# A change to a kernel

A Trainium2 kernel in raw Bass. Each change is traced through the code before it is run; then its result is given, and at the end why.

## The inputs

From the reference program:

~~~python
D_MODEL = 2048
BATCH = 1
SEQ = 256
DEPTH = 1
HEAD_DIM = 128
N_HEADS_SB = (D_MODEL // HEAD_DIM) // 2
N_HEADS_DSA = (D_MODEL // HEAD_DIM) - N_HEADS_SB
SB_WIDTH = N_HEADS_SB * HEAD_DIM
DSA_WIDTH = N_HEADS_DSA * HEAD_DIM
IDX_HEADS = 16
IDX_DIM = 64
TOPK_MAX = 256
ROPE_THETA = 500000.0
ROPE_FRACTION = 4
D_FF = 5504
CONV_WIDTH = 3
Q_BLOCK = 128
EPS = 1e-6
NEG_BIG = -1e30
COL_SIZES = (
    SB_WIDTH, SB_WIDTH, SB_WIDTH,
    DSA_WIDTH, HEAD_DIM, HEAD_DIM,
    IDX_HEADS * IDX_DIM, IDX_DIM,
    IDX_HEADS,
)
IN_COLS = sum(COL_SIZES)
SPLIT_POINTS = tuple(int(v) for v in np.cumsum(COL_SIZES)[:-1])
_first_inputs = first_inputs
_narrow_inputs = first_inputs
DEPTH_2 = 2
CHUNK = 64
A_HEADS = 6
A_DIM = A_HEADS * HEAD_DIM
B_HEADS = 6
B_Q_LORA = 512
B_KV_LORA = 256
B_NOPE = 128
B_ROPE = 64
B_V = 128
B_DIM = B_HEADS * B_V
ROPE_THETA_2 = 10000.0
C_HEADS = 4
C_QK = 64
C_V = 2 * C_QK
C_DIM = C_HEADS * C_V
REL_BUCKETS = 32
REL_MAX_DIST = 128
def setup_inputs(seed=0):
    out = dict(first_inputs(seed))
    for name, value in second_inputs(seed + 1).items():
        if name != "x":
            out[name + "_2"] = value
    return out
def setup_inputs(seed=0):
    import zlib
    import numpy as np
    out = dict(_drawn_inputs(seed))
    spreads = {}
    factors = {'norm_g_2': 8.0,
     'b_forget_2': 4.833,
     'mla_q_norm_g_2': 8.0,
     'w_uq_2': 4.701,
     'mla_kv_norm_g_2': 8.0,
     'w_ukv_2': 3.452,
     'lambda_q1_2': 8.0,
     'lambda_k1_2': 8.0,
     'lambda_q2_2': 64.0,
     'lambda_k2_2': 64.0,
     'diff_subln_g_2': 8.0,
     'rel_bias_2': 2.907,
     'final_norm_g_2': 8.795}
    for name, (base, spread) in spreads.items():
        noise = np.random.default_rng([zlib.crc32(name.encode()), seed]).standard_normal(out[name].shape)
        drawn = base * np.exp(spread * noise) if base else spread * noise
        out[name] = __import__('jax').numpy.asarray(drawn.astype(out[name].dtype))
    for name, factor in factors.items():
        out[name] = (out[name] * factor).astype(out[name].dtype)
    return out
~~~

## The kernel

This version passes the check below. Parts that the changes do not touch are left out, as marked.

~~~python
from contextlib import ExitStack
import numpy as np
import concourse.bass as bass
from concourse import mybir
F32 = mybir.dt.float32
F32R = mybir.dt.float32r
I32 = mybir.dt.int32
ALU = mybir.AluOpType
ACT = mybir.ActivationFunctionType
AX = mybir.AxisListType
P = 128
T = 256
D = 2048
KT = D // P
HD = 128
EPS = 1e-6
# ... lines 17 to 20 left out
QSB, KSB, VSB, QDS, KDS, VDS, QIX, KIX, WIX = 0, 1024, 2048, 3072, 4096, 4224, 4352, 5376, 5440
# ... lines 22 to 68 left out
def build_program(nc, x, c, positions, w_ada, b_ada, norm1_g, w_in, sb_norm_g, dsa_norm_g, w_out, norm2_g,
# ... lines 70 to 76 left out
    with ctx:
        def sb(name, cols, dt=F32):
            return ctx.enter_context(nc.sbuf_tensor(name, [P, cols], dt))
        X = sb("X", 2 * D)
# ... lines 81 to 83 left out
        with nc.sbuf_tensor("BELOW", [P, LATENT[0]], F32), nc.sbuf_tensor("LATHI", [P, 1536], F32R) as LATHI, \
                nc.sbuf_tensor("BETWEEN", [P, LATENT[1] - LATENT[0] - 1536], F32), \
                nc.sbuf_tensor("LATLO", [P, 1536], F32R) as LATLO:
            pass
        BIG = sb("BIG", 2 * W2)
# ... lines 89 to 91 left out
        WK = sb("WK", 3072)
        KX = sb("KX", 256)
        CST = sb("CST", C_W)
        PV = sb("PV", V_W)
        MODC = sb("MODC", 96)
        BADA = sb("BADA", 96)
        SM = sb("SM", 388)
        PS = ctx.enter_context(nc.psum_tensor("PS", [P, 8, 512], F32))
        sems = {}
        def S(name):
            if name not in sems:
                sems[name] = ctx.enter_context(nc.semaphore(name))
            return sems[name]
# ... lines 105 to 114 left out
        Xv = X[:, :].rearrange("p (h d) -> p h d", h=2)
        XN = BIG[:, 0:2 * D].rearrange("p (h d) -> p h d", h=2)
# ... lines 117 to 126 left out
        ST = SM[:, 128:160]
        WCOL = SM[:, 160:176]
        NMX, SUMS, RINV = SM[:, 176:180], SM[:, 180:184], SM[:, 184:188]
# ... lines 130 to 133 left out
        STT_ = SM[:, 228:236]
        TR0 = SM[:, 236:384]
        OSC, R1 = SM[:, 384:386], SM[:, 386:388]
        CB = AD[:, 0:1024].rearrange("p (a k) -> p a k", a=4)
        QN = AD[:, 1024:2560].rearrange("p (i h x) -> p i h x", i=6, h=2)
        QR = AD[:, 2560:3328].rearrange("p (h w) -> p h w", h=2)
# ... lines 140 to 230 left out
        def keep_busy(pe, bank, n):
            for _ in range(n):
                pe.matmul(PS[:, bank, :], ident, CST[:, 0:512], start=True, stop=True)
# ... lines 234 to 236 left out
        def hi(act, gs, reg, per_slot, j, size):
# ... lines 238 to 242 left out
            act.activation(WHI[:, (q % HL) * GR:(q % HL) * GR + size], r, ACT.Copy).then_inc(S("hi_done"), 1)
# ... lines 244 to 276 left out
        def ada_load(sp, u, kt):
# ... lines 278 to 282 left out
            if ada_head(u):
                src = wada_v[:, kt, 0:4096].rearrange("p (v n) -> p v n", v=2)[:, :, 512 * u:512 * u + 512]
                dst = ada_slot(u, kt).rearrange("p (v n) -> p v n", v=2)
            else:
                dst = ada_slot(u, kt)
                src = wada_v[:, kt, u * 1024:u * 1024 + 1024] if isinstance(u, int) else \
                    wada_v[:, kt, bass.ds(u * 1024, 1024)]
            sp.dma_start(dst, src).then_inc(head_in[t % 12] if ada_head(u) else ada_in[kt % 4], 16)
# ... lines 291 to 316 left out
        def ada_reduce(pe, u, bank=7):
# ... lines 318 to 324 left out
        def ada_sum_out(dve, u, bank=7):
            dve.wait_ge(S("ada_sum"), u - 3)
            dve.tensor_copy(ada_acc(u)[:, 0:T], PS[:, bank, 0:T]).then_inc(S("ada_sum_out"), 1)
        def ada_sum_turn(pe, u, bank=7):
            pe.wait_ge(S("ada_sum_out"), u - 3)
# ... lines 330 to 355 left out
        def ada_out(dve, u, bank=7):
            dve.wait_ge(S("ada_red"), u + 1)
            if ada_head(u):
                src = PS[:, 7, T:2 * T].rearrange("p (i v j z) -> p v j i z", i=2, v=2, j=2)
                for v in range(2):
                    mod, b = (t[:, 16 * v + 4 * u:16 * v + 4 * u + 4].rearrange("p (j i) -> p j i", i=2) for t in (MODC, BADA))
                    op = dve.tensor_tensor(mod, src[:, v, :, :, 0], b, ALU.add)
            else:
                src = PS[:, bank, T:2 * T].rearrange("p (i j z) -> p j i z", i=2, j=4)
                mod, b = (t[:, 8 * u:8 * u + 8].rearrange("p (j i) -> p j i", i=2) for t in (MODC, BADA))
                op = dve.tensor_tensor(mod, src[:, :, :, 0], b, ALU.add)
# ... lines 367 to 374 left out
        def chunk_sp(sp, ph, it, par, n=None, ada=None):
            n = n or ph.n
            for s in range(ph.spc):
# ... lines 378 to 380 left out
                src = ph.w[s * 4 * P:s * 4 * P + rows, :].rearrange("(k p) n -> p k n", p=P)
                rs, sem = raw_slot(gs), raw_in[gs % RAW]
                if not ph.gates:
                    cs = it * (2 * ph.n) + par * ph.n
                    sl = slice(cs, cs + n) if isinstance(cs, int) else bass.ds(cs, n)
                    dst = rs[:, 0:(rows // P) * n].rearrange("p (k n) -> p k n", n=n)
                    sp.dma_start(dst, src[:, :, sl]).then_inc(sem, 16)
                else:
                    dst = rs[:, 0:4 * n].rearrange("p (k v n) -> p k v n", v=2, n=n // 2)
                    for v in range(2):
                        cs = it * ph.n + (par * (ph.n // 2) + v * DFF)
                        sl = slice(cs, cs + n // 2) if isinstance(cs, int) else bass.ds(cs, n // 2)
                        sp.dma_start(dst[:, :, v, :], src[:, :, sl]).then_inc(sem, 16)
                if ada is not None:
# ... lines 395 to 403 left out
        def chunk_dve(dve, ph, it, par, n=None, before=None, ada=None):
            for s in range(ph.spc):
# ... lines 406 to 410 left out
                if ada is not None:
                    for kt in ada_kts(ada[1], par * 4 + s):
                        ada_mac(dve, ada[0], kt)
                    if par == 1 and ada[1] == 3 and s == 2:
                        ada_sum_out(dve, ada[0])
                    if par == 1 and ada[1] == 3 and s == 3:
                        ada_out(dve, ada[0])
        def before_of(it, par):
# ... lines 419 to 425 stand in the diff
            kn, o = min(4, pc.kts), 0
            src = pc.w[s * 4 * P:(s * 4 + kn) * P, :].rearrange("(k p) n -> p k n", p=P)
            dst = raw_slot(gs)[:, 0:kn * pc.n].rearrange("p (k n) -> p k n", n=pc.n)
            for c0, n in pc.cols:
                sp.dma_start(dst[:, :, o:o + n], src[:, :, c0:c0 + n]).then_inc(raw_in[gs % RAW], 16)
# ... lines 431 to 438 left out
        def head_pe(pe, q):
            c, s = HEAD[q // 2]
            gi, n = 2 * s + q % 2, 496
            pe.wait_ge(S("h_lo"), gi + 1)
# ... lines 443 to 450 left out
        def first_out(act, pc, count):
            act.wait_ge(S("mm_done"), count)
            for m in range(2):
                bank, o = PS[:, 2 * (pc.cn % 2 if pc.cn > 2 else pc.cn) + m, :], 0
                for i, (c0, n) in enumerate(pc.cols):
                    if pc.tt:
                        op = act.activation(tiles(B1, c0 + 2 * m * P, P, 2),
                                            bank.rearrange("p (j h x) -> p j h x", j=2, h=2), ACT.Copy)
                    else:
                        op = act.activation(B1[:, m, c0:c0 + n], bank[:, o:o + n], ACT.Copy)
# ... lines 461 to 471 left out
        def loads_out(i):
            at = [3] * 4 + [min(t + 7, 31) for t in MAC_OUT[:-4]]
            return [IN_MACS + k for k, t in enumerate(at) if t == i]
        def head_mac(dve, q):
            for m, t in enumerate(MAC_AT):
# ... lines 477 to 499 left out
        LATH, LATL = (t[:, :].rearrange("p (k t) -> p k t", t=T) for t in (LATHI, LATLO))
# ... lines 501 to 515 left out
        def piece_pe(pe, pc, after, stat=None):
            b, n = pc.cn % 2, pc.n
            hh, hl = (LATH, LATL) if pc.kts < 16 else (HHv, HLv)
            for gi in range(2 * pc.spc):
# ... lines 520 to 523 left out
                if stat is not None:
                    pe.wait_ge(S("h_lo"), stat + (pc.kt0 + gi * pc.kg) // 2 + 1)
                parts = []
                for k in range(pc.kg):
                    kt, o = pc.kt0 + gi * pc.kg + k, (q % HL) * GR + k * n
                    for t in range(pc.tt):
                        w = slice(o + t * P, o + (t + 1) * P)
# ... lines 531 to 540 left out
        def piece_out(eng, who, pc):
# ... lines 542 to 548 left out
            for m in range(2) if both else (0,) if who == "act" else (1,):
                src, dst = bank_out(pc, m)
# ... lines 551 to 555 left out
                elif pc.kind == "gate":
                    eng.activation(dst, src, ACT.Silu, scale=OSC[:, m:m + 1]).then_inc(done, 1)
                elif who == "act":
                    eng.activation(dst, src, ACT.Copy, scale=OSC[:, m:m + 1] if pc.kind == "x" else 1.0).then_inc(done, 1)
                elif pc.kind == "x":
                    eng.tensor_scalar(dst, src, OSC[:, m:m + 1], None, ALU.mult).then_inc(done, 1)
                else:
                    eng.tensor_copy(dst, src).then_inc(done, 1)
# ... lines 564 to 566 left out
        def bank_out(pc, m):
# ... lines 568 to 577 left out
            dst = (QR if pc.kind == "q" else B2)[:, :, pc.rest:pc.rest + n]
# ... lines 579 to 589 left out
        def block2_input(eng, who, l, first=None, second=None, beside=None, stat=None, lat_stat=None):
# ... lines 591 to 620 left out
        def out2_start(eng, who, l, tally, chain=None):
            g0 = place[f"w_out_2{l}"][0]
            st0 = tally.at("st")
            def split(i):
                if who == "act":
# ... lines 626 to 628 left out
                    eng.activation(HHR[:, i, :], merged2(i), ACT.Copy).then_inc(S("st_hi"), 1)
# ... lines 630 to 648 left out
        def half_load(sp, gs, j, src):
            if j == 0:
                ge(sp, S("lo_done"), 2 * (gs - 3))
            sp.dma_start(raw_slot(gs)[:, j * GR:(j + 1) * GR], src).then_inc(raw_in[gs % RAW], 16)
        def down_load(sp, i):
            half_load(sp, place["w_down"][0] + i // 2, i % 2, w_down[0][i * P:(i + 1) * P, 0:GR])
        def kout(eng, who, name, w, kts, src, tally, macs=None, wait=None, beside=None, second=None,
# ... lines 656 to 664 left out
            for i in range(2 * kts):
# ... lines 666 to 674 left out
                elif who == "act":
                    if split and i not in split_ahead:
# ... lines 677 to 679 left out
                        eng.activation(sth[:, r, :], src(kt), ACT.Copy).then_inc(S("st_hi"), 1)
                    if i not in ahead:
                        weight_hi(i)
                elif who == "dve":
                    if split and i not in split_ahead:
# ... lines 685 to 687 left out
                        eng.tensor_tensor(stl[:, r, :], src(kt), sth[:, r, :].bitcast(F32), ALU.subtract)\
# ... lines 689 to 714 left out
                if macs:
# ... lines 716 to 718 left out
                    elif who == "dve":
                        for k, t in enumerate(macs):
# ... lines 721 to 739 left out
        def last_two(pe, q, parts):
            def terms(k, t, last):
# ... lines 742 to 744 left out
                return pe.matmul(o, lh, wl, start=False, stop=last)
# ... lines 746 to 756 left out
        def last_four(pe, q, parts, rows):
# ... lines 758 to 770 left out
            for t in (1, 3):
                for k in range(4):
                    mm = terms(k, t)
                    if t == 3:
                        mm.then_inc(S("mm_done"), 1)
# ... lines 776 to 782 stand in the diff
                    eng.wait_ge(S("tile_done"), tally.add("td"))
                else:
                    eng.wait_ge(S("mm_done"), q_end)
            for t in range(4):
                i, n2, h = 4 * c + t, t // 2, t % 2
                col = c * 1024 + n2 * 512
                xs = Xv[:, h, col:col + 512]
                ps = PS[:, 4 * c + t, :]
                k = tally.add("add")
                if not gated:
                    if who == "dve":
                        product_done(t)
                        eng.tensor_tensor(xs, ps, xs, ALU.add).then_inc(S("x_add"), 1)
                    continue
                tmp = WK[:, (i % 4) * 512:(i % 4 + 1) * 512]
                g = tally.add("gated")
                own = own_last and t == 3
                if who == "dve":
                    if between and t == 2:
                        between(eng)
                    product_done(t)
                    if i >= 4:
                        eng.wait_ge(S("x_add"), k - 4)
                    eng.wait_ge(S("gr_row"), rows)
# ... lines 807 to 820 stand in the diff
            for step in range(3):
                chain(dve.tensor_tensor(t, y, y, ALU.mult))
                chain(dve.scalar_tensor_tensor(t, t, -0.5, ms, ALU.mult, ALU.mult))
                if step < 2:
                    chain(dve.scalar_tensor_tensor(y, t, 1.5, y, ALU.add, ALU.mult))
            dve.scalar_tensor_tensor(r, t, 1.5, y, ALU.add, ALU.mult).then_inc(S("rm_r"), 1)
        def rms(eng, who, parts, widths, tally, chain=None):
            n = len(parts)
            sq = tally.add("rm_sq", n)
            k = tally.add("rm")
            s, ms, y, r, t = ST[:, 0:n], ST[:, 8:8 + n], ST[:, 16:16 + n], ST[:, 24:24 + n], STT_[:, 0:n]
            if who == "act":
                for i, (src, junk) in enumerate(parts):
                    eng.activation(junk, src, ACT.Square, accum_out=ST[:, i:i + 1]).then_inc(S("rm_sq"), 1)
            elif who == "dve":
                eng.wait_ge(S("rm_sq"), sq)
                i = 0
                while i < n:
                    j = i
                    while j < n and widths[j] == widths[i]:
                        j += 1
                    op = eng.tensor_scalar(ms[:, i:j], s[:, i:j], 1.0 / widths[i], EPS, ALU.mult, ALU.add)
                    i = j
                chain(op)
# ... lines 845 to 852 stand in the diff
                               accum_out=ST[:, 2 * n + h:2 * n + h + 1]).then_inc(S("rm_sq"), 1)
        def xn_junk(n, h):
            return XN[:, h, n * 512:(n + 1) * 512]
        def b1_junk(n, h):
            return B1[:, h, QSB + n * 512:QSB + (n + 1) * 512]
        def rms_x(eng, who, x0, tally, chain=None):
            sq = tally.add("rm_sq", 8)
# ... lines 860 to 871 stand in the diff
        FG = WK[:, 0:D]
        def last_x(h, n):
            return Xv[:, h, n * 512:(n + 1) * 512]
        def final_gain(dve, h, n, sq, tally):
            dve.wait_ge(S("rm_sq"), sq)
            tally.add("x_g")
            dve.tensor_tensor(last_x(h, n), last_x(h, n), FG[:, n * 512:(n + 1) * 512], ALU.mult).then_inc(S("x_g"), 1)
        def final_tail(eng, who, tally, chain=None):
            td, sq, rm, x0 = tally.at("td"), tally.at("rm_sq"), tally.at("rm"), 28
            q_end = 2 * place["w_out_21"][0] + 32
            def square(h, n, k):
                eng.wait_ge(S("x_add"), x0 + k)
                eng.activation(xn_junk(n, h), last_x(h, n), ACT.Square, accum_out=ST[:, 2 * n + h:2 * n + h + 1])\
                   .then_inc(S("rm_sq"), 1)
            def add(h, n):
                eng.tensor_tensor(last_x(h, n), PS[:, 2 * n + h, :], last_x(h, n), ALU.add).then_inc(S("x_add"), 1)
            def root(h):
                col = lambda c: ST[:, c + h:c + h + 1]
                total, ms, half, y, t = col(10), col(12), col(14), col(16), col(18)
                chain(eng.scalar_tensor_tensor(total, col(8), col(4), col(6), ALU.add, ALU.add))
                eng.tensor_scalar(half, total, -0.5 / D, -0.5 * EPS, ALU.mult, ALU.add)
                chain(eng.tensor_scalar(ms, total, 1.0 / D, EPS, ALU.mult, ALU.add))
                chain(eng.tensor_scalar(y.bitcast(I32), ms.bitcast(I32), -0.5, RSQRT_SEED, ALU.mult, ALU.add))
# ... lines 895 to 900 left out
            def scaled_gain(h, n):
                eng.scalar_tensor_tensor(last_x(h, n), last_x(h, n), ST[:, 24 + h:25 + h], FG[:, n * 512:(n + 1) * 512],
                                         ALU.mult, ALU.mult).then_inc(S("y_dve"), 1)
            def scaled(h, a, b):
                eng.activation(Xv[:, h, a:b], Xv[:, h, a:b], ACT.Copy, scale=ST[:, 24 + h:25 + h])\
                   .then_inc(S("y_act"), 1)
            if who == "dve":
                chain(eng.tensor_tensor(ST[:, 8:10], ST[:, 0:2], ST[:, 2:4], ALU.add))
# ... lines 909 to 913 left out
                eng.wait_ge(S("rm_sq"), sq + 2)
# ... lines 915 to 921 left out
                eng.wait_ge(S("rm_sq"), sq + 4)
                root(1)
                scaled_gain(1, 3)
                eng.tensor_scalar(last_x(1, 2), last_x(1, 2), ST[:, 25:26], None, ALU.mult).then_inc(S("y_dve"), 1)
# ... lines 926 to 936 left out
        def prep_norm(eng, who, tally, chain=None, x0=None, before_scale=None):
            if x0 is None:
                k = rms(eng, who, [(Xv[:, h, :], XN[:, h, :]) for h in range(2)], [D, D], tally, chain)
            else:
                k = rms_x(eng, who, x0, tally, chain)
            tally.add("xn", 2)
            if before_scale:
# ... lines 944 to 954 stand in the diff
        def prep_w_in(who, tally):
            def go(eng, kp):
                if who == "pe":
                    if kp < 7:
                        ge(eng, S("h_dve"), kp)
                    else:
                        eng.wait_ge(S("ada_out"), 4)
                turn_split(eng, who, kp, tally, lambda j, h: XN[:, h, (2 * kp + j) * P:(2 * kp + j + 1) * P],
                           lambda kt: SCOL[:, kt:kt + 1], lambda kt: MODC[:, kt:kt + 1], 6 if kp < 7 else 7)
# ... lines 964 to 970 stand in the diff
            x0 = 8 + 8 * l
            def go(eng, kp):
                if who == "pe":
                    eng.wait_ge(S("x_add"), x0 + 2 * (kp // 2 + 1))
# ... lines 975 to 978 left out
                turn_split(eng, who, kp, tally, lambda j, h: Xv[:, h, (2 * kp + j) * P:(2 * kp + j + 1) * P],
                           scale, None, X_BANKS[kp], TAIL[:, 0:1024])
# ... lines 981 to 990 left out
        def late_x(who, prep, add=None):
            at = {"pe": {1: (4,), 2: (5, 6), 3: (7,)}, "dve": {3: (4,), 4: (5,), 5: (6,), 6: (7,)},
                  "act": {4: (4,), 5: (5,), 6: (6,), 7: (7,)}}[who]
            hooks = {gi: (lambda e, kps=kps: [prep(e, kp) for kp in kps]) for gi, kps in at.items()}
# ... lines 995 to 1001 stand in the diff
            if who == "pe":
                if bank is None:
                    ge(eng, S("h_dve"), t0 - 3)
                for j in range(2):
                    for h in range(2):
                        mm = eng.transpose(pb[:, (2 * j + h) * P:(2 * j + h + 1) * P], src(j, h), ident)
                mm.then_inc(S("h_tr"), 1)
                return
            f = (WK if ft is None else ft)[:, (t0 % 2) * 512:(t0 % 2 + 1) * 512]
            hh, hl = dst or (HH[:, kp * 512:(kp + 1) * 512], HLO[:, kp * 512:(kp + 1) * 512])
            if who == "dve":
                eng.wait_ge(S("h_tr"), t0 + 1)
# ... lines 1014 to 1024 stand in the diff
                eng.wait_ge(S("h_act"), t0 + 1)
                eng.tensor_tensor(hl, f, hh.bitcast(F32), ALU.subtract).then_inc(S("h_lo"), 1)
        def input_norm(who, l, tally, chain=None):
            def stats(eng):
                if who == "act" and l == 0:
                    eng.wait_ge(S("x_add"), 16)
                if who == "act" and l == 1:
                    eng.wait_ge(S("x_add"), 24)
                rms(eng, who, [(Xv[:, h, :], XN[:, h, :]) for h in range(2)], [D, D], tally, chain)
                if who == "dve":
                    chain(eng.tensor_copy(R1, ST[:, 24:26]))
            def final_norm(eng, h):
                eng.wait_ge(S("fin_in"), 16)
                eng.scalar_tensor_tensor(Xv[:, h, :], Xv[:, h, :], R1[:, h:h + 1], AD[:, 1024:1024 + D],
                                         ALU.mult, ALU.mult).then_inc(S("x_fin"), 1)
            def again(eng):
                if who == "act":
                    eng.wait_ge(S("x_fin"), 2)
                rms(eng, who, [(Xv[:, h, :], XN[:, h, :]) for h in range(2)], [D, D], tally, chain)
            def signal_scale(eng):
                op = eng.tensor_tensor(OSC, R1, ST[:, 24:26], ALU.mult) if l == 0 else eng.tensor_copy(OSC, R1)
# ... lines 1046 to 1074 left out
        def turn(eng, who, jobs, tally, bank=None):
            for src, dst, nj, scale in jobs:
                m = tally.at("tr")
                tally.add("tr")
                b = 4 + m % 4 if bank is None else bank
                mine = who == ("act" if m % 2 == 0 else "dve")
                if who == "pe":
                    if bank is None:
# ... lines 1083 to 1086 left out
                    for j in range(nj):
                        for h in range(2):
                            mm = eng.transpose(PS[:, b, (2 * j + h) * P:(2 * j + h + 1) * P], src(j, h), ident)
                    mm.then_inc(S("tr_full"), 1)
                elif mine:
                    eng.wait_ge(S("tr_full"), m + 1)
                    pb = PS[:, b, 0:nj * T].rearrange("p (j h x) -> p j h x", j=nj, h=2)
                    if scale is None:
                        if who == "act":
                            op = eng.activation(dst, pb, ACT.Copy)
                        else:
                            op = eng.tensor_copy(dst, pb)
                    else:
                        for j in range(nj):
                            if who == "act":
                                op = eng.activation(dst[:, j], pb[:, j], ACT.Copy, scale=scale[j])
                            else:
                                op = eng.tensor_scalar(dst[:, j], pb[:, j], scale[j], None, ALU.mult)
# ... lines 1105 to 1118 left out
        def softmax_steps(eng, who, jobs, tally, chain=None, banks=None):
# ... lines 1120 to 1173 left out
            def dve_logits(i):
# ... lines 1175 to 1179 left out
                for hf in range(2):
                    eng.tensor_tensor_reduce(blk(LG[b], hf), blk(scores(job, m), hf), job["mask"](hf, b),
                                             -job["scale"], 3e38, ALU.add, ALU.min,
                                             NMX[:, 2 * b + hf:2 * b + hf + 1]).then_inc(S("sm_lg"), 1)
            def act_exp(i):
# ... lines 1185 to 1188 left out
                for hf in range(2):
                    eng.wait_ge(S("sm_lg"), 2 * m + hf + 1)
                    eng.activation(blk(PR[b], hf), blk(LG[b], hf), ACT.Exp, bias=NMX[:, 2 * b + hf:2 * b + hf + 1],
                                   scale=-1.0, accum_out=SUMS[:, 2 * b + hf:2 * b + hf + 1]).then_inc(S("sm_p"), 1)
            def act_pt(i):
# ... lines 1194 to 1199 left out
                eng.activation(PT[u % 2], bank(1)[:, 0:384], ACT.Copy).then_inc(S("sm_pt_out"), 1)
# ... lines 1201 to 1237 left out
        def rope(eng, chain, view, start, heads, pitch, off, half, cos, sin, tmp):
# ... lines 1239 to 1242 left out
            t = [tmp[:, i * n:(i + 1) * n].rearrange("p (h a x) -> p h a x", h=2, a=heads) for i in range(4)]
# ... lines 1244 to 1261 left out
        def up_pe(pe, it, par, nt, stat=None, after=None, ada=None):
            cn = it * 2 + par
            for s in range(up.spc):
                gs, reg = slot_of(up, it, par, s)
                for j in range(2):
# ... lines 1267 to 1274 stand in the diff
                    pe.wait_ge(S("hi_done"), reg * 2 + (q + 1))
# ... lines 1276 to 1281 stand in the diff
                    if hi_first:
                        pe.wait_ge(S("h_lo"), stat + 1)
                        for k, t in tiles_:
                            pe.matmul(ffn_tile(par, t), WHI[:, wt[k, t]], HLv[:, k, :], start=False, stop=False)
# ... lines 1286 to 1293 left out
                    if ada is not None and par == 1 and ada[1] == 3 and gi == 3:
                        ada_reduce(pe, ada[0])
                    if ada is not None and par == 1 and ada[1] == 3 and gi == 5:
# ... lines 1297 to 1300 left out
        def ffn_act_tap2(act, it, par, nt):
# ... lines 1302 to 1305 left out
            for t in range(2 * nt):
                op = act.activation(T1[:, t, :], ffn_tile(par, t), ACT.Identity, scale=ffn_w(3, t, nt),
                                    bias=ffn_w(0, t, nt))
# ... lines 1309 to 1324 left out
        def ffn_dve_gate(dve, cn, nt):
            n = nt * T
            dve.wait_ge(S("ff_silu"), cn + 1)
            o = slice(cn * 2 * T, cn * 2 * T + n) if isinstance(cn, int) else bass.ds(cn * (2 * T), n)
            dve.tensor_tensor(BIG[:, o], WK[:, n:2 * n], EG[:, 0:n], ALU.mult).then_inc(S("ff_out"), 1)
        def ffn_pool_taps(pool, cn, nt):
            f = slice(2 * cn, 2 * cn + nt) if isinstance(cn, int) else bass.ds(cn * 2, nt)
# ... lines 1332 to 1338 left out
        def gate_row_out(eng, who, z):
# ... lines 1340 to 1344 left out
            elif who == "act":
                eng.wait_ge(S("gr_turn"), z + 1)
                eng.activation(GTMP, PS[0:KT, 7 - z, 0:P], ACT.Copy).then_inc(S("gr_tmp"), 1)
# ... lines 1348 to 1351 left out
        def gate_row_in(sp, z, c, dst):
            row = gate_dram[z].ap().rearrange("(c k) p -> c (k p)", c=2)[c:c + 1, :]
            sp.dma_start(dst, row.broadcast_to((P, 1024))).then_inc(S("gr_row"), 16)
# ... lines 1355 to 1359 left out
        def run_up(eng, who, prep, stat=None, tally=None):
            def pair(it, pars, ada=None, stat=None, gate=False):
                for par in pars:
# ... lines 1363 to 1365 left out
                    pit, ppar = before_of(it, par)
                    pc = None if first else (it * 2 + (par - 1))
                    if who == "sp":
                        chunk_sp(eng, up, it, par, n, ada)
# ... lines 1370 to 1376 stand in the diff
                              first_hooks(who, prep, 4) if first else {0: lambda e: gate_row_out(e, who, 1)} if gate and par else None,
                              ada)
                        if isinstance(it, int) and 1 <= cn <= 3:
                            idle_turns(eng, 6)
# ... lines 1381 to 1386 left out
                            prep(eng, kp)
                    elif who == "act":
                        chunk_act(eng, up, it, par, n, {
                            4: lambda e: (gate_row_out(e, who, 1) if gate and par else None,
# ... lines 1391 to 1396 stand in the diff
                           .then_inc(S("h_lo"), 1)
                        up_lo(eng, 1)
                        for q in range(2, 8):
                            prep(eng, q)
# ... lines 1401 to 1406 left out
                    elif who == "pool" and first:
                        tally.add("ts")
                        eng.wait_ge(S("h_lo"), stat + 1)
# ... lines 1410 to 1413 left out
            pair(0, (0, 1), stat=stat)
# ... lines 1415 to 1435 left out
        HF, LF = SPARE[:, 0:2 * D], SPARE[:, 2 * D:4 * D]
# ... lines 1437 to 1498 left out
        def sb_exp_act(act, hp):
# ... lines 1500 to 1502 left out
            act.activation(SBE[hp], SBE[hp], ACT.Exp, scale=-1.0).then_inc(S("sb_exp"), 1)
        def sb_ln_act(act, hp):
            act.wait_ge(S("sb_exp"), hp + 1)
            act.activation(SBE[hp], SBE[hp], ACT.Ln, bias=1.0).then_inc(S("sb_l"), 1)
# ... lines 1507 to 1525 left out
        def ds_norm(eng, who, tally, chain=None):
# ... lines 1527 to 1555 left out
        SC = TAIL1[:, 2150:2534]
        MD, SCW = WK[:, 2304:2688], WK[:, 2688:3072]
# ... lines 1558 to 1572 left out
        def ix_act(act, gi):
            act.wait_ge(S("ix_mm"), gi + 1)
            ge(act, S("ix_used"), gi - 1)
            act.activation(RL[:, gi % 2, :].rearrange("p (a n) -> p a n", a=2), PS[:, 4:6, :], ACT.Relu,
                           scale=1.0 / 32).then_inc(S("ix_relu"), 1)
# ... lines 1578 to 1597 left out
        def topk_step(dve, chain, k):
# ... lines 1599 to 1603 left out
            elif k <= TOPK // 8:
                src = SC if k == 1 else SCW
# ... lines 1606 to 1632 left out
        def turn1(eng, who, k):
            src, dst, nj = turn_jobs1()[k]
# ... lines 1635 to 1665 left out
        def block1_beside(eng, who, tally, chain=None):
# ... lines 1667 to 1722 left out
        def norm_turn(eng, who, k):
# ... lines 1724 to 1729 left out
            elif who == ("act" if k % 2 == 0 else "dve"):
                eng.wait_ge(S("m1_full"), k + 1)
                pb = PS[:, 4 + k, :].rearrange("p (j h x) -> p j h x", j=2, h=2)
                for j in range(2):
                    dst, sc = tiles(B1, KSB + 2 * k * P, P, 2)[:, j], PV[:, V_SB + 2 * k + j:V_SB + 2 * k + j + 1]
# ... lines 1735 to 1753 left out
        def stick_breaking_rest(eng, who, tally, chain=None):
# ... lines 1755 to 1874 left out
        def forget_step(eng, who, l):
# ... lines 1876 to 1881 left out
            def act_ln():
# ... lines 1883 to 1885 left out
                eng.activation(fa, fa, ACT.Exp, scale=-1.0).then_inc(S("fx_steps"), 1)
                eng.wait_ge(S("fx_steps"), 2 * l + 2)
                eng.activation(fa, fa, ACT.Ln, bias=1.0).then_inc(S("fx_ln"), 1)
# ... lines 1889 to 1905 left out
            def act_rows():
                eng.wait_ge(S("cum_turn"), l + 1)
                eng.activation(CTMP, PS[0:12, 6, P:T], ACT.Copy).then_inc(S("cum_tmp"), 1)
# ... lines 1909 to 1917 left out
        def block2_beside(eng, who, l, tally, chain=None):
# ... lines 1919 to 1984 left out
        def block2_tail(eng, who, l, tally, chain=None):
# ... lines 1986 to 2009 left out
        def latent_split(eng, who, l, kp, tally):
# ... lines 2011 to 2013 left out
            turn_split(eng, who, kp, tally, lambda j, h: b2(h, col(2 * kp + j)), sc, None,
                       dst=tuple(t[:, kp * 512:(kp + 1) * 512] for t in (LATHI, LATLO)))
        def latent_norm(eng, part, l, tally, chain=None):
# ... lines 2017 to 2035 left out
        def diff_stats(eng, who, l, tally, chain=None):
# ... lines 2037 to 2052 left out
        def _(sp):
            ty = Tally()
            sp.dma_start(TR0[:, 0:16], c.rearrange("a (p k) -> p (a k)", p=P)).then_inc(S("c_in"), 16)
            for u in range(4):
                for kt in range(KT):
                    ada_load(sp, u, kt)
                    if u == 0 and kt in (1, 4):
                        h = kt // 4
                        sp.dma_start(Xv[:, h, :], x[0, h * P:(h + 1) * P, :]).then_inc(S("x_in"), 16)
# ... lines 2062 to 2101 left out
            for h, o, by_act, by_dve in ((0, 0, 1, 0), (0, 1024, 2, 1), (1, 1024, 2, 3), (1, 0, 3, 3)):
                sp.wait_ge(S("y_act"), by_act)
                ge(sp, S("y_dve"), by_dve)
                sp.dma_start(out[0, h * P:(h + 1) * P, o:o + 1024], Xv[:, h, o:o + 1024]).then_inc(S("y_out"), 16)
            sp.wait_ge(S("y_out"), 64)
        @block.scalar
        def _(act):
# ... lines 2109 to 2111 left out
            act.activation(TR0[:, 32:48], TR0[:, 0:16], ACT.Exp, scale=-1.0).then_inc(S("c_exp"), 1)
# ... lines 2113 to 2170 left out
            for l in range(2):
# ... lines 2172 to 2176 left out
                kout(act, "act", f"w_out_2{l}", w_out_2[l], 16, merged2, ty, beside=early_x("act", 1, prep, None) if l == 0
                     else lambda e, kt: (rms_x_squares(e, 24, 0, xn_junk), ty.add("rm_sq", 4)) if kt == 8 else None,
# ... lines 2179 to 2183 left out
        def _(dve):
# ... lines 2185 to 2272 left out
            def add_out(e, kt):
                if kt == 1:
                    kout_add(e, "dve", "w_out", 16, 0, ty, True, GROW1, 32)
                if kt == 6:
                    ada_sum_out(e, 8, 1)
                if kt == 8:
                    ada_out(e, 8, 1)
# ... lines 2280 to 2286 stand in the diff
               .then_inc(S("scol"), 1)
            dve.wait_ge(S("scol"), 5)
            dve.wait_ge(S("x_add"), 8)
            prep_norm(dve, "dve", ty, chain, x0=0)
            run_up(dve, "dve", prep_turn("dve", lambda kt: SCOL[:, kt:kt + 1], lambda kt: MODC[:, 48 + kt:49 + kt], ty),
                   stat=ty.at("ts"))
# ... lines 2293 to 2297 left out
            def gains(i):
                if i == 0:
                    dve.wait_ge(S("fin_in"), 32)
                final_gain(dve, i % 2, i // 2, ty.add("rm_sq"), ty)
# ... lines 2302 to 2313 left out
        def _(pool):
# ... lines 2315 to 2320 left out
            for z in range(2):
                kout_add(pool, "pool", "w_out", 16, z, ty, True, own_last=z == 1)
            run_up(pool, "pool", prep, stat=ty.at("ts"), tally=ty)
# ... lines 2324 to 2345 left out
        def _(pe):
# ... lines 2347 to 2350 left out
            rows = BIG[:, 2 * D:2 * D + 6 * P].rearrange("p (t x) -> p t x", t=6)
# ... lines 2352 to 2356 left out
            normed(pe, 2)
# ... lines 2358 to 2396 left out
                    ada_reduce(e, 8, 1)
                if kt == 6:
                    ada_sum_turn(e, 8, 1)
            kout(pe, "pe", "w_out", w_out[0], 16, None, ty, beside=reduce_8, order=W_OUT_ORDER,
# ... lines 2401 to 2407 stand in the diff
            run_up(pe, "pe", prep_turn("pe", None, None, ty), stat=ty.at("ts"))
            keep_busy(pe, 7, 5)
            pe.wait_ge(S("ff_conv"), UPN)
            stat = ty.at("ts")
            prep = prep_x("pe", 0, None, ty)
            kout(pe, "pe", "w_down", w_down[0], FT, None, ty, beside=early_x("pe", 0, prep, None))
            for l in range(2):
                base = ty.at("ts") + 4
                block2_input(pe, "pe", l, first=late_x("pe", prep), second=input_norm("pe", l, ty),
                             beside=block2_beside(pe, "pe", l, ty), stat=stat, lat_stat=lambda base=base: base)
                stat = ty.at("ts")
# ... lines 2419 to 2427 left out
def kernel(**inputs):
# ... lines 2429 to 2436 left out
    args["out"] = nc.dram_tensor("out", (1, T, D), F32, kind="ExternalOutput").ap()
# ... lines 2438 to 2440 left out
~~~

## The check

Each version is built for the chip and then run in the instruction-level simulator with its race detector on. The run must end, and the outputs must be finite and agree with the reference within bounds. A version can fail by a data race, a semaphore race, a deadlock, NaN or inf, wrong values, a read of memory that it has not written, or a refusal by the build. The simulator fills memory that was never written with NaN and refuses most reads of bytes that still belong to an earlier tile.

## Change 1, to the kernel above

~~~diff
--- before.py
+++ after.py
@@ -419,7 +419,8 @@
             return (it, 0) if par == 1 else (it - 1, 1)
         def first_hooks(who, prep, lead=3):
             if who == "pe":
-                return {gi: (lambda e, kp=gi + lead: prep(e, kp)) for gi in range(8 - lead)}
+                return {gi: (lambda e, kp=gi + lead: (normed(e, 5) if kp == lead else None, prep(e, kp)))
+                        for gi in range(8 - lead)}
             return {gi: (lambda e, kp=gi: prep(e, kp)) for gi in range(8)}
         def slot_sp(sp, pc, gs, s):
             ge(sp, S("lo_done"), 2 * (gs - 3))
@@ -776,7 +777,7 @@
                 if t == 1:
                     mm.then_inc(S("tile_done"), 1)
         def kout_add(eng, who, name, kts, c, tally, gated, gate_row=None, rows=64, own_last=False, between=None,
-                     before_own=None):
+                     after_own=None):
             q_end = 2 * place[name][0] + (c + 1) * kts
             def product_done(t):
                 if c == 1 and t < 3:
@@ -807,14 +808,13 @@
                     row = gate_row[c][:, n2 * 512:(n2 + 1) * 512]
                     eng.tensor_tensor(tmp, ps, row, ALU.mult).then_inc(S("x_gated"), 1)
                     if own:
-                        if before_own:
-                            before_own(eng)
                         eng.wait_ge(S("x_gated"), g)
-                        eng.wait_ge(S("x_add"), k - 1)
-                        eng.tensor_tensor(xs, xs, tmp, ALU.add).then_inc(S("x_add"), 1)
+                        eng.tensor_tensor(xs, xs, tmp, ALU.add).then_inc(S("x_own"), 1)
+                        if after_own:
+                            after_own(eng)
                 elif who == "pool" and not own:
                     eng.wait_ge(S("x_gated"), g)
-                    eng.tensor_tensor(xs, xs, tmp, ALU.add).then_inc(S("x_add"), 1)
+                    eng.tensor_tensor(xs, xs, tmp, ALU.add).then_inc(S("x_add"), 2 if own_last and t == 2 else 1)
         RSQRT_SEED = 1597463007.0
         def rsqrt(dve, r, y, t, ms, chain):
             chain(dve.tensor_scalar(y.bitcast(I32), ms.bitcast(I32), -0.5, RSQRT_SEED, ALU.mult, ALU.add))
@@ -845,8 +845,12 @@
                 rsqrt(eng, r, y, t, ms, chain)
                 eng.wait_ge(S("rm_r"), k)
             return k
-        def rms_x_squares(act, x0, c, junk):
-            for i in range(4 * c, 4 * c + 4):
+        def own_square(dve):
+            dve.wait_ge(S("x_own"), 1)
+            dve.tensor_tensor_reduce(xn_junk(3, 1), Xv[:, 1, 1536:2048], Xv[:, 1, 1536:2048], 1.0, 0.0, ALU.mult, ALU.add,
+                                     ST[:, 7:8]).then_inc(S("rm_sq"), 1)
+        def rms_x_squares(act, x0, c, junk, last=None):
+            for i in range(4 * c, last or 4 * c + 4):
                 n, h = i // 2, i % 2
                 act.wait_ge(S("x_add"), x0 + i + 1)
                 act.activation(junk(n, h), Xv[:, h, n * 512:(n + 1) * 512], ACT.Square,
@@ -860,12 +864,11 @@
             k = tally.add("rm")
             ms, y, r, t = ST[:, 8:10], ST[:, 16:18], ST[:, 24:26], STT_[:, 0:2]
             if who == "act":
-                rms_x_squares(eng, x0, 1, xn_junk)
+                rms_x_squares(eng, x0, 1, xn_junk, 7)
             elif who == "dve":
                 eng.wait_ge(S("rm_sq"), sq)
-                chain(eng.tensor_tensor(ST[:, 0:4], ST[:, 0:4], ST[:, 4:8], ALU.add))
-                chain(eng.tensor_tensor(ST[:, 0:2], ST[:, 0:2], ST[:, 2:4], ALU.add))
-                chain(eng.tensor_scalar(ms, ST[:, 0:2], 1.0 / D, EPS, ALU.mult, ALU.add))
+                chain(eng.tensor_reduce(R1, ST[:, 0:8].rearrange("p (n h) -> p h n", h=2), AX.X, ALU.add))
+                chain(eng.tensor_scalar(ms, R1, 1.0 / D, EPS, ALU.mult, ALU.add))
                 rsqrt(eng, r, y, t, ms, chain)
                 eng.wait_ge(S("rm_r"), k)
             return k
@@ -944,11 +947,16 @@
                 before_scale(eng)
             if who == "act":
                 eng.wait_ge(S("rm_r"), k)
-            for sl in (slice(0, 512), slice(512, D)):
+            for i, sl in enumerate((slice(0, 512), slice(512, D)) if x0 is None else
+                                   (slice(0, 256), slice(256, 1024), slice(1024, D))):
+                if who == "dve" and i == 2:
+                    break
                 if who == "act":
                     eng.activation(XN[:, 0, sl], Xv[:, 0, sl], ACT.Copy, scale=ST[:, 24:25]).then_inc(S("xn_act"), 1)
                 elif who == "dve":
                     eng.tensor_scalar(XN[:, 1, sl], Xv[:, 1, sl], ST[:, 25:26], None, ALU.mult).then_inc(S("xn_dve"), 1)
+        def last_scaled(dve):
+            dve.tensor_scalar(XN[:, 1, 1024:D], Xv[:, 1, 1024:D], ST[:, 25:26], None, ALU.mult).then_inc(S("xn_dve"), 1)
         def normed(pe, n):
             pe.wait_ge(S("xn_act"), n)
             pe.wait_ge(S("xn_dve"), n)
@@ -964,7 +972,8 @@
             return go
         def prep_turn(who, scale, bias, tally):
             return lambda eng, kp: turn_split(eng, who, kp, tally, lambda j, h: XN[:, h, (2 * kp + j) * P:
-                                                                                  (2 * kp + j + 1) * P], scale, bias)
+                                                                                  (2 * kp + j + 1) * P], scale, bias,
+                                              halves=kp == 0)
         X_BANKS = [0, 1, 0, 1, 4, 5, 6, 7]
         assert all(place[f"w_in_2{l}"][1] % 2 == 1 for l in range(2))
         def prep_x(who, l, scale, tally):
@@ -995,7 +1004,7 @@
             if who == "dve":
                 hooks[2] = add
             return hooks
-        def turn_split(eng, who, kp, tally, src, scale, bias, bank=None, ft=None, dst=None):
+        def turn_split(eng, who, kp, tally, src, scale, bias, bank=None, ft=None, dst=None, halves=False):
             t0 = tally.at("ts")
             tally.add("ts")
             pb = PS[:, 4 + t0 % 4 if bank is None else bank, :]
@@ -1014,11 +1023,17 @@
                 ge(eng, S("h_lo"), t0 - 1)
                 for j in range(2):
                     kt = 2 * kp + j
+                    if halves and j == 1:
+                        op.then_inc(S("half_dve"), 1)
                     op = eng.tensor_scalar(f[:, j * T:(j + 1) * T], pb[:, j * T:(j + 1) * T], scale(kt),
                                            None if bias is None else bias(kt), ALU.mult,
                                            ALU.bypass if bias is None else ALU.add)
                 op.then_inc(S("h_dve"), 1)
             elif who == "act":
+                if halves:
+                    eng.wait_ge(S("half_dve"), 1)
+                    eng.activation(hh[:, 0:T], f[:, 0:T], ACT.Copy).then_inc(S("half_act"), 1)
+                    hh, f = hh[:, T:2 * T], f[:, T:2 * T]
                 eng.wait_ge(S("h_dve"), t0 + 1)
                 eng.activation(hh, f, ACT.Copy).then_inc(S("h_act"), 1)
             elif who == "pool":
@@ -1267,8 +1282,10 @@
                     q, gi = 2 * gs + j, 2 * s + j
                     if gi == 0:
                         ge(pe, S("ff_conv"), cn - 1)
-                    if stat is not None:
-                        pe.wait_ge(S("h_lo" if gi else "h_act"), stat + gi + 1)
+                    if stat is not None and gi:
+                        pe.wait_ge(S("h_lo"), stat + gi + 1)
+                    elif stat is not None:
+                        pe.wait_ge(S("half_act"), 1)
                     tiles_ = [(k, t) for k in range(2) for t in range(2 * nt)]
                     wt = {(k, t): slice((q % HL) * GR + (k * 2 * nt + t) * P, (q % HL) * GR + (k * 2 * nt + t + 1) * P)
                           for k, t in tiles_}
@@ -1276,6 +1293,8 @@
                     hi_first = stat is not None and gi == 0
                     for k, t in tiles_:
                         kt, o = 2 * gi + k, ffn_tile(par, t)
+                        if hi_first and (k, t) == (1, 0):
+                            pe.wait_ge(S("h_act"), stat + 1)
                         pe.matmul(o, WHI[:, wt[k, t]], HHv[:, kt, :], start=kt == 0 and t % 2 == 0, stop=False)
                         if not hi_first:
                             pe.matmul(o, WHI[:, wt[k, t]], HLv[:, kt, :], start=False, stop=False)
@@ -1370,7 +1389,7 @@
                     elif who == "pe":
                         if first:
                             for kp in range(4):
-                                if kp == 2:
+                                if kp == 1:
                                     normed(eng, 4)
                                 prep(eng, kp)
                         up_pe(eng, it, par, 2 if n is None else 1, stat if first else None,
@@ -1391,6 +1410,7 @@
                                           ffn_act_tap2(e, pit, ppar, 2)), 7: lambda e: ffn_act_silu(e, pc, 2)})
                     elif who == "dve" and first:
                         prep(eng, 0)
+                        last_scaled(eng)
                         prep(eng, 1)
                         eng.wait_ge(S("h_act"), stat + 1)
                         eng.tensor_tensor(HLO[:, 0:512], WK[:, 0:512], HH[:, 0:512].bitcast(F32), ALU.subtract)\
@@ -2280,7 +2300,8 @@
             kout(dve, "dve", "w_out", w_out[0], 16, merged1_src, ty, macs=MAC_OUT, beside=add_out, order=W_OUT_ORDER,
                  ahead=(0, 8, 9), early=stick_breaking_rest(dve, "dve", ty, chain), wait=stick_breaking_rows("dve"))
             kout_add(dve, "dve", "w_out", 16, 1, ty, True, GROW1, 32, own_last=True, between=lambda e: up_lo(e, 0),
-                     before_own=lambda e: ada_sum_out(e, 9, 2))
+                     after_own=lambda e: ada_sum_out(e, 9, 2))
+            own_square(dve)
             ada_out(dve, 9, 2)
             dve.wait_ge(S("ada_out"), 10)
             dve.scalar_tensor_tensor(SCOL, MODC[:, 64:80], 1.0, PV[:, V_N2:V_N2 + 16], ALU.add, ALU.mult)\
@@ -2401,7 +2422,7 @@
                  early=stick_breaking_rest(pe, "pe", ty))
             ada_reduce(pe, 9, 2)
             ada_sum_turn(pe, 9, 2)
-            keep_busy(pe, 3, 6)
+            keep_busy(pe, 3, 4)
             pe.wait_ge(S("ada_out"), 10)
             prep_norm(pe, "pe", ty)
             normed(pe, 3)
~~~

### Trace

1. The hunks in order.
- `first_hooks`: PE calls `normed(e, 5)` before `prep` at `kp == lead`; touches `xn_act`, `xn_dve`.
- `kout_add`: `before_own` becomes `after_own`; the own add drops its wait `x_add >= k - 1` and increments `x_own`; the pool add at `t == 2` increments `x_add` by 2 when `own_last`.
- `own_square`: new VectorE square of `Xv[:, 1, 1536:2048]` into `xn_junk(3, 1)` and `ST[:, 7:8]`; `rms_x_squares` gains `last`.
- `rms_x`: ScalarE squares i = 4..6 only; one `tensor_reduce` into `R1` replaces two adds.
- `prep_norm`: three slices when `x0` is given, VectorE does two; `last_scaled` does the third.
- `prep_turn`, `turn_split`: `halves` at kp 0; `half_dve`, `half_act`, bank `4 + t0 % 4`, `WK`, `HH`.
- `up_pe`: first group waits `half_act`, and `h_act` before (k, t) = (1, 0).
- `run_up`: `normed(eng, 4)` moves to kp 1; `last_scaled` goes between the first two preps.
- VectorE main: `after_own`, `own_square`. PE main: `keep_busy` 6 to 4.

2. `x_add` for `w_out`. For c = 0 the pool calls with `own_last=False`: four adds, values 1 to 4. For c = 1, `own_last=True`: t = 0 gives 5, t = 1 gives 6, t = 2 jumps to 8, t = 3 is skipped. The total is still 8, so the later constants 16, 24 and 28 stand. The meaning has moved: 8 now says that pool tile t = 2, `Xv[:, 0, 1536:2048]`, is done, and nothing about the own add on `Xv[:, 1, 1536:2048]`. The value 7 is never held.

3. Waiters below 8. VectorE waits `k - 4` = 1..4 for i = 4..7 before reusing `tmp`. ScalarE waits `x0 + i + 1` = 5, 6, 7 for i = 4, 5, 6. Could the wait for 7 be met by different increments? Only the pool increments `x_add` in this phase, and the jump from 6 to 8 is the single event that passes 7. Its tile, n = 3, h = 0, is the one that square i = 6 reads. How the detector treats a threshold that an increment steps over, the Trainium skill does not say; the lines give one satisfying increment.

4. Waiters for 8. The printed one is `dve.wait_ge(S("x_add"), 8)` before `prep_norm(dve, ..., x0=0)`. VectorE then reads `Xv[:, 1, sl]`. Tiles with h = 1 are i = 1, 3, 5 (pool, values 2, 4, 6) and i = 7 (own add). Is the own add ordered? `own_square` opens with `dve.wait_ge(S("x_own"), 1)`, earlier on the same queue, and that increment rides on the add. ScalarE scaling reads h = 0 only. The `w_down` adds reach the tile after the whole up phase, which depends on `xn_dve`.

5. The own add. It waits `x_gated >= g` for its `tmp` (`WK[:, 1536:2048]`, i = 7), and writes a tile no pool add touches. The dropped wait only ordered two increments of `x_add`, of which one no longer exists. `ada_sum_out(e, 9, 2)` follows, waits `ada_sum >= 6`, and reads bank 2, while the products of c = 1 sit in banks 4 to 7. PE needs `ada_sum_out` only in `ada_sum_turn`, which does not gate `x_gated`; no cycle forms.

6. `own_square`. Operand order matches `dve_logits`: out, in0, in1, scale 1.0, initial 0.0, mult, add, accumulator; all fp32 SBUF from partition 0. It writes `XN[:, 1, 1536:2048]` and `ST[:, 7]`, the bytes that ScalarE's eighth square wrote, since 2·3 + 1 = 7. Are earlier readers of those `BIG` bytes finished? The add before it waited through `product_done(3)` for `mm_done >= q_end`, the end of the `w_out` matmuls, and the old square depended on that same add. What else occupies `BIG` there is left out. ScalarE concurrently writes `ST[:, 4:7]` and junk (2,0), (2,1), (3,0): disjoint bytes.

7. `rm_sq`. `sq = tally.add("rm_sq", 8)`: four squares for c = 0, three from `range(4, 7)`, one from VectorE, total 8. Two engines now increment it. Can `eng.wait_ge(S("rm_sq"), sq)` pass early? It asks for the full eight, and later increments come only from `input_norm`, after `x_add >= 16`. An intermediate wait for these eight squares is not among the printed lines. The call `rms_x_squares(e, 24, 0, xn_junk)` has `last=None` and keeps i = 0..3.

8. The reduce. `ST[:, 0:8]` as `p h n` has element 2n + h; reducing X sums n into `R1`, shape [P, 2]. `chain` orders it before the `tensor_scalar` into `ms`. `R1 = SM[:, 386:388]` is written before read here, and `input_norm` rewrites it with `tensor_copy(R1, ST[:, 24:26])` before `final_norm` reads it. Only summation order changes.

9. `xn_act`, `xn_dve`. First norm gives 2 each. Second: 3 covers 0:256, 4 covers 256:1024, 5 covers 1024:D. Transpose kp reads columns 256·kp to 256·kp + 256. kp 0 follows `normed(pe, 3)`; kp 1..3 read 256:1024 after `normed(eng, 4)`; kp 4..7 come from hooks with lead 4, the first preceded by `normed(e, 5)`. VectorE reaches 5 through `last_scaled`, placed after `prep(eng, 0)`, which needs only `h_tr` of kp 0. No cycle. A PE call of `first_hooks` with lead 3 elsewhere would wait for 5 too early; only the lead-4 call is printed. `tally.add("xn", 2)` is unchanged and no printed line reads it.

10. `last_scaled`. It overwrites `XN[:, 1, 1024:D]`, junk of square i = 5 and of `own_square`, both counted in the earlier `rm_sq >= sq` wait. `ST[:, 25:26]` is covered by `wait_ge(rm_r, k)` and next rewritten in `input_norm`.

11. Halves. At j = 1, `op` is still the j = 0 instruction and gets `half_dve`; the j = 1 instruction gets `h_dve`. ScalarE reads `f[:, 0:256]` from `WK`, not PSUM, so no bank is shared with VectorE's second read. `h_act >= stat + 1` rides on the second copy; is the first copy of `HH[:, 0:256]` covered for VectorE's subtract? The Trainium skill's PSUM page states ScalarE's queue is strict FIFO, and every `rm_sq` style count here relies on engine-attached increments; the subtract of 0:512 rests on that order. `halves` occurs once, so both new semaphores end at 1.

12. `up_pe`, gi = 0: k = 0 reads `HHv[:, 0]` after `half_act`, k = 1 reads `HHv[:, 1]` after `h_act >= stat + 1`. Did the old `h_act` wait also free the output banks? `half_act` still descends from the norm, hence from `x_gated`, and `ada_out >= 10` precedes it on PE. `keep_busy(pe, 3, 4)` only shortens filler. Two... three semaphores are added; the total cannot be formed.

13. No fault was followed to a failure. The riskiest new accesses are the VectorE reads of `Xv[:, 1, 1536:2048]`, closed by `dve.wait_ge(S("x_own"), 1)`, and the wait for 7 across the jump to 8, met by one increment. The forecast is a pass, with a semaphore race as the main residual.

Verdict before the run: it passes the check (chance of passing: 69 in 100).

### Result

The version passed the check. It also gave the right result on a Trainium2 chip.

## Why change 1 passed

A near version failed with a data race:

~~~text
PsumBankConflict: PSUM bank conflict (core 0): DVE READ(PS) and the earlier PE WRITE(PS) both use PSUM bank 4, partitions 0-31, and nothing orders them: the earlier instruction is PE instruction #2397 and engine DVE is only synchronized with PE instructions through #2395.
Prior Instruction I-11821 :  PE Matmult out=[dt.float32@PS_set+2432:[[4096, 128], [1, 128]]] in=[dt.float32@CST_set:[[1560, 128], [1, 128]], dt.float32@BIG_set+2176:[[13452, 128], [1, 128]]] start_tensor_calc=True stop_tensor_calc=True is_transpose=True tile_size=(128, 128) tile_position=(0, 0)  update:S[h_tr]++1
[cut]
~~~

From that version to this one:

~~~diff
--- before.py
+++ after.py
@@ -1015,6 +1015,4 @@
                     for h in range(2):
                         mm = eng.transpose(pb[:, (2 * j + h) * P:(2 * j + h + 1) * P], src(j, h), ident)
-                    if halves and j == 0:
-                        mm.then_inc(S("half_tr"), 1)
                 mm.then_inc(S("h_tr"), 1)
                 return
@@ -1022,8 +1020,5 @@
             hh, hl = dst or (HH[:, kp * 512:(kp + 1) * 512], HLO[:, kp * 512:(kp + 1) * 512])
             if who == "dve":
-                if halves:
-                    eng.wait_ge(S("half_tr"), 1)
-                else:
-                    eng.wait_ge(S("h_tr"), t0 + 1)
+                eng.wait_ge(S("h_tr"), t0 + 1)
                 ge(eng, S("h_lo"), t0 - 1)
                 for j in range(2):
@@ -1031,5 +1026,4 @@
                     if halves and j == 1:
                         op.then_inc(S("half_dve"), 1)
-                        eng.wait_ge(S("h_tr"), t0 + 1)
                     op = eng.tensor_scalar(f[:, j * T:(j + 1) * T], pb[:, j * T:(j + 1) * T], scale(kt),
                                            None if bias is None else bias(kt), ALU.mult,
~~~

The most fragile place is the halved `turn_split` at kp 0, where all four transposes write one bank, `pb`. VectorE's unchanged `eng.wait_ge(S("h_tr"), t0 + 1)` precedes both `tensor_scalar` reads, and `h_tr` rides on the last transpose. The halving begins only downstream: after `half_dve`, ScalarE reads `f` in `WK`, which is SBUF.

The near version started a stage earlier. VectorE waited on `half_tr`, raised after the j = 0 transposes, and met `h_tr` only before j = 1. The message's writer, I-11821, has output offset 2432 = 4·512 + 384 and input offset 2176 = 2048 + 128: bank 4, kp 0, j = 1, h = 1, carrying `update:S[h_tr]++1`. VectorE is synchronized through #2395, two PE instructions before #2397, which fits `half_tr` on j = 0, h = 1. The reader's line is cut from the message; in the near version the only VectorE read of `pb` between the `half_tr` wait and the `h_tr` wait is the j = 0 `tensor_scalar` on columns 0:256, disjoint from 384:512.

The rule comes from the message and from the Trainium skill's page "PSUM — Partial Sum Buffer": two engines must be ordered per bank and quadrant, whatever the columns. That page reports error status and wrong reads on trn2; no chip run of the near version is shown.

The second delicate place, the own add that `x_add` no longer counts, has VectorE's later reads of its tile ordered by `dve.wait_ge(S("x_own"), 1)`.

The trace in hindsight. Steps 2 to 4 and 9 carried the forecast; their counts recompute. Step 11 checked ScalarE against VectorE on the bank but not PE against VectorE, and never credited the `h_tr` wait; step 13 ranked other accesses as riskiest.

Step 7 is false in "later increments come only from `input_norm`": `rms_x_squares(e, 24, 0, xn_junk)` and `square` in `final_tail` also increment `rm_sq`, later still, so its conclusion stands. Step 9 is false in "needs only `h_tr` of kp 0": VectorE's `prep(eng, 0)` also waits in `ge(eng, S("h_lo"), t0 - 1)`, a count from earlier turns, so still no cycle forms.

The pass settles, for the simulator only, step 3's wait for 7 across the jump from 6 to 8, and step 11's reliance on `h_act` covering the first ScalarE copy, argued from queue order rather than completion. Steps 6 (other occupants of `BIG`) and 9 (other `first_hooks` calls) rested on left-out lines.

To carry over, when a PE → VectorE → ScalarE hand-off is split into halves to start consumers earlier, check that every PSUM reader is still ordered against every PE write into that bank and quadrant, not just into its own columns. The halving can begin once the data is in SBUF.
